# Sample-side streaming attention: unroll the batch-group loop on every engine and carry the chunk pipeline across group boundaries

A Trainium2 kernel in raw Bass, reviewed for correctness before it was run.

## The reference

~~~python
import math
import jax, jax.numpy as jnp
from jax import lax
import numpy as np
D_MODEL = 2048
BATCH = 1
SEQ = 512
DEPTH = 1
DEC_BATCH = 8
DEC_SEQ = 8
PAST_LEN = 4096
PAGE_SIZE = 128
D_HEAD = 128
H_SB = 4
H_DSA = 6
KV_DSA = 2
H_NSA = 6
KV_NSA = 2
G_DSA = H_DSA // KV_DSA
G_NSA = H_NSA // KV_NSA
D_MIX = (H_SB + H_DSA + H_NSA) * D_HEAD
IDX_HEADS = 4
IDX_DIM = 64
DSA_TOPK = 256
CMP_BLOCK = 32
SLC_BLOCK = 64
SLC_TOPN = 16
WINDOW = 512
NUM_BUCKETS = 32
MAX_DISTANCE = 1024
Q_BLOCK = 128
EPS = 1e-6
NEG = -1e30
POS_PAD = 1 << 30
SPLITS = (
    ('sb_q', (H_SB, D_HEAD)), ('sb_k', (H_SB, D_HEAD)), ('sb_v', (H_SB, D_HEAD)), ('sb_g', (H_SB * D_HEAD,)),
    ('dsa_q', (H_DSA, D_HEAD)), ('dsa_k', (KV_DSA, D_HEAD)), ('dsa_v', (KV_DSA, D_HEAD)), ('dsa_g', (H_DSA * D_HEAD,)),
    ('idx_q', (IDX_HEADS, IDX_DIM)), ('idx_k', (IDX_DIM,)), ('idx_w', (IDX_HEADS,)),
    ('nsa_q', (H_NSA, D_HEAD)), ('nsa_kc', (KV_NSA, D_HEAD)), ('nsa_vc', (KV_NSA, D_HEAD)),
    ('nsa_ks', (KV_NSA, D_HEAD)), ('nsa_vs', (KV_NSA, D_HEAD)), ('nsa_kw', (KV_NSA, D_HEAD)),
    ('nsa_vw', (KV_NSA, D_HEAD)), ('nsa_g', (H_NSA * D_HEAD,)), ('nsa_bg', (3, H_NSA)),
)
D_IN = sum(math.prod(s) for _, s in SPLITS)
QUERY_KEYS = ('sb_q', 'sb_g', 'dsa_q', 'dsa_g', 'idx_q', 'idx_w', 'nsa_q', 'nsa_g', 'nsa_bg')
kernel_name = 'hybrid_stickbreak_dsa_nsa_step'
def rmsnorm(x, g):
    xf = x.astype(jnp.float32)
    y = xf * lax.rsqrt(jnp.mean(xf * xf, axis=-1, keepdims=True) + EPS)
    return (y * g.astype(jnp.float32)).astype(x.dtype)
def masked_softmax(logits, mask):
    logits = jnp.where(mask, logits.astype(jnp.float32), NEG)
    m = jnp.max(logits, axis=-1, keepdims=True)
    e = jnp.where(mask, jnp.exp(logits - m), 0.0)
    return e / jnp.maximum(jnp.sum(e, axis=-1, keepdims=True), 1e-30)
def t5_bucket(dist):
    n = jnp.maximum(dist, 0)
    exact = NUM_BUCKETS // 2
    nf = jnp.maximum(n, 1).astype(jnp.float32)
    large = exact + (jnp.log(nf / exact) / math.log(MAX_DISTANCE / exact) * (NUM_BUCKETS - exact)).astype(jnp.int32)
    large = jnp.minimum(large, NUM_BUCKETS - 1)
    return jnp.where(n < exact, n, large)
def grouped_bias(table, dist, n_kv):
    b = table[t5_bucket(dist)]
    tq, l, h = b.shape
    return b.reshape(tq, l, n_kv, h // n_kv).transpose(0, 2, 3, 1)[None]
def project(h, w_in):
    bsz, t = h.shape[:2]
    p = h @ w_in
    out, off = {}, 0
    for name, shape in SPLITS:
        width = math.prod(shape)
        out[name] = p[..., off:off + width].reshape(bsz, t, *shape)
        off += width
    return out
def compress(kv, pe, w1, w2):
    bsz, l = kv.shape[:2]
    nc = l // CMP_BLOCK
    blk = kv[:, :nc * CMP_BLOCK].reshape(bsz, nc, CMP_BLOCK, 2, KV_NSA, D_HEAD) + pe
    blk = blk.transpose(0, 1, 3, 4, 2, 5).reshape(bsz, nc, 2, KV_NSA, CMP_BLOCK * D_HEAD)
    hid = jax.nn.silu(jnp.einsum('bcpki,pkie->bcpke', blk, w1))
    return jnp.einsum('bcpke,pkef->bcpkf', hid, w2)
def stick_breaking(q, k, v, q_pos, k_pos):
    z = jnp.einsum('bqhd,bkhd->bhqk', q, k).astype(jnp.float32) * (D_HEAD ** -0.5)
    causal = k_pos[None, :] < q_pos[:, None]
    log_keep = jnp.where(causal, jax.nn.log_sigmoid(-z), 0.0)
    log_after = lax.cumsum(log_keep, axis=3, reverse=True) - log_keep
    a = jnp.where(causal, jnp.exp(jax.nn.log_sigmoid(z) + log_after), 0.0)
    return jnp.einsum('bhqk,bkhd->bqhd', a.astype(v.dtype), v)
def dsa_attention(q, iq, iw, k, v, ik, q_pos, k_pos, table):
    bsz, tq = q.shape[:2]
    l = k.shape[1]
    top = min(DSA_TOPK, l // 4)
    s = jnp.einsum('bqhi,bki->bqhk', iq, ik)
    score = jnp.einsum('bqhk,bqh->bqk', jax.nn.relu(s), iw).astype(jnp.float32)
    causal = k_pos[None, :] <= q_pos[:, None]
    score = jnp.where(causal[None], score, -jnp.inf)
    vals, idx = lax.top_k(score, top)
    valid = jnp.isfinite(vals)
    k_sel = jax.vmap(lambda a, i: a[i])(k, idx)
    v_sel = jax.vmap(lambda a, i: a[i])(v, idx)
    pos_sel = k_pos[idx]
    qg = q.reshape(bsz, tq, KV_DSA, G_DSA, D_HEAD)
    logits = jnp.einsum('bqkgd,bqskd->bqkgs', qg, k_sel).astype(jnp.float32) * (D_HEAD ** -0.5)
    bias = table[t5_bucket(q_pos[None, :, None] - pos_sel)]
    bias = bias.reshape(bsz, tq, top, KV_DSA, G_DSA).transpose(0, 1, 3, 4, 2)
    p = masked_softmax(logits + bias, valid[:, :, None, None, :])
    o = jnp.einsum('bqkgs,bqskd->bqkgd', p.astype(v.dtype), v_sel)
    return o.reshape(bsz, tq, H_DSA, D_HEAD)
def nsa_attention(q, gates, cmp_k, cmp_v, slc_k, slc_v, win_k, win_v, q_pos, k_pos, win_pos, table):
    bsz, tq = q.shape[:2]
    l = slc_k.shape[1]
    nc = cmp_k.shape[1]
    scale = D_HEAD ** -0.5
    dt = q.dtype
    qg = q.reshape(bsz, tq, KV_NSA, G_NSA, D_HEAD)
    cmp_end = k_pos[CMP_BLOCK - 1::CMP_BLOCK]
    lc = jnp.einsum('bqkgd,bckd->bqkgc', qg, cmp_k).astype(jnp.float32) * scale
    lc = lc + grouped_bias(table, q_pos[:, None] - cmp_end[None, :], KV_NSA)
    pc = masked_softmax(lc, (cmp_end[None, :] <= q_pos[:, None])[None, :, None, None, :])
    o_cmp = jnp.einsum('bqkgc,bckd->bqkgd', pc.astype(dt), cmp_v)
    ns = -(-l // SLC_BLOCK)
    imp = jnp.sum(pc, axis=3)
    imp = jnp.pad(imp, ((0, 0), (0, 0), (0, 0), (0, 2 * ns - nc))).reshape(bsz, tq, KV_NSA, ns, 2).sum(-1)
    blk = jnp.arange(ns, dtype=jnp.int32)[None, :]
    q_blk = (q_pos // SLC_BLOCK)[:, None]
    adm = (blk <= q_blk)[None, :, None, :]
    forced = ((blk == 0) | (blk == q_blk) | (blk == q_blk - 1))[None, :, None, :]
    score = jnp.where(adm, jnp.where(forced, 1e4, imp), -jnp.inf)
    n_sel = min(SLC_TOPN, ns)
    vals, sel = lax.top_k(score, n_sel)
    sel_ok = jnp.isfinite(vals)
    pad = ns * SLC_BLOCK - l
    def blocks(a):
        a = jnp.pad(a, ((0, 0), (0, pad), (0, 0), (0, 0)))
        return a.reshape(bsz, ns, SLC_BLOCK, KV_NSA, D_HEAD).transpose(0, 3, 1, 2, 4)
    bi = jnp.arange(bsz)[:, None, None, None]
    hi = jnp.arange(KV_NSA)[None, None, :, None]
    ks = blocks(slc_k)[bi, hi, sel]
    vs = blocks(slc_v)[bi, hi, sel]
    pos_blk = jnp.pad(k_pos, (0, pad), constant_values=POS_PAD).reshape(ns, SLC_BLOCK)[sel]
    ok = (pos_blk <= q_pos[None, :, None, None, None]) & sel_ok[..., None]
    ls = jnp.einsum('bqkgd,bqknsd->bqkgns', qg, ks).astype(jnp.float32) * scale
    tbl = table.reshape(NUM_BUCKETS, KV_NSA, G_NSA).transpose(1, 0, 2)
    bs = tbl[jnp.arange(KV_NSA)[None, None, :, None, None], t5_bucket(q_pos[None, :, None, None, None] - pos_blk)]
    bs = jnp.moveaxis(bs, -1, 3)
    ls = (ls + bs).reshape(bsz, tq, KV_NSA, G_NSA, n_sel * SLC_BLOCK)
    ps = masked_softmax(ls, ok.reshape(bsz, tq, KV_NSA, 1, n_sel * SLC_BLOCK))
    o_slc = jnp.einsum('bqkgs,bqksd->bqkgd', ps.astype(dt), vs.reshape(bsz, tq, KV_NSA, n_sel * SLC_BLOCK, D_HEAD))
    lw = jnp.einsum('bqkgd,bwkd->bqkgw', qg, win_k).astype(jnp.float32) * scale
    lw = lw + grouped_bias(table, q_pos[:, None] - win_pos[None, :], KV_NSA)
    wmask = (win_pos[None, :] <= q_pos[:, None]) & (q_pos[:, None] - win_pos[None, :] < WINDOW)
    pw = masked_softmax(lw, wmask[None, :, None, None, :])
    o_win = jnp.einsum('bqkgw,bwkd->bqkgd', pw.astype(dt), win_v)
    g = jax.nn.sigmoid(gates.astype(jnp.float32)).astype(dt).reshape(bsz, tq, 3, KV_NSA, G_NSA, 1)
    o = g[:, :, 0] * o_cmp + g[:, :, 1] * o_slc + g[:, :, 2] * o_win
    return o.reshape(bsz, tq, H_NSA, D_HEAD)
def build_keys(sb_kv, dsa_kv, idx_k, nsa_kv, pe, w1, w2):
    cmp = compress(nsa_kv[:, :, :2], pe, w1, w2)
    return dict(sb_k=sb_kv[:, :, 0], sb_v=sb_kv[:, :, 1], dsa_k=dsa_kv[:, :, 0], dsa_v=dsa_kv[:, :, 1],
                idx_k=idx_k, cmp_k=cmp[:, :, 0], cmp_v=cmp[:, :, 1], slc_k=nsa_kv[:, :, 2], slc_v=nsa_kv[:, :, 3])
def mix(qd, q_pos, kd, k_pos, win_kv, win_pos, rel_bias):
    bsz, tq = qd['sb_g'].shape[:2]
    o_sb = stick_breaking(qd['sb_q'], kd['sb_k'], kd['sb_v'], q_pos, k_pos)
    o_dsa = dsa_attention(qd['dsa_q'], qd['idx_q'], qd['idx_w'], kd['dsa_k'], kd['dsa_v'], kd['idx_k'],
                          q_pos, k_pos, rel_bias[:, :H_DSA])
    o_nsa = nsa_attention(qd['nsa_q'], qd['nsa_bg'], kd['cmp_k'], kd['cmp_v'], kd['slc_k'], kd['slc_v'],
                          win_kv[:, :, 0], win_kv[:, :, 1], q_pos, k_pos, win_pos, rel_bias[:, H_DSA:])
    return jnp.concatenate([
        o_sb.reshape(bsz, tq, -1) * jax.nn.silu(qd['sb_g']),
        o_dsa.reshape(bsz, tq, -1) * jax.nn.silu(qd['dsa_g']),
        o_nsa.reshape(bsz, tq, -1) * jax.nn.silu(qd['nsa_g']),
    ], axis=-1)
def new_rows(p):
    sb = jnp.stack([p['sb_k'], p['sb_v']], axis=2)
    dsa = jnp.stack([p['dsa_k'], p['dsa_v']], axis=2)
    nsa = jnp.stack([p['nsa_kc'], p['nsa_vc'], p['nsa_ks'], p['nsa_vs']], axis=2)
    win = jnp.stack([p['nsa_kw'], p['nsa_vw']], axis=2)
    return sb, dsa, p['idx_k'], nsa, win
def prompt_layer(x, w_in, w_out, g_pre, g_post, pe, w1, w2, rel_bias):
    bsz, s, _ = x.shape
    p = project(rmsnorm(x, g_pre), w_in)
    sb, dsa, idx, nsa, win = new_rows(p)
    kd = build_keys(sb, dsa, idx, nsa, pe, w1, w2)
    k_pos = jnp.arange(s, dtype=jnp.int32)
    win_pad = jnp.pad(win, ((0, 0), (WINDOW, 0), (0, 0), (0, 0), (0, 0)))
    nq = s // Q_BLOCK
    qblocks = {n: jnp.swapaxes(p[n].reshape(bsz, nq, Q_BLOCK, *p[n].shape[2:]), 0, 1) for n in QUERY_KEYS}
    def block(args):
        qd, start = args
        q_pos = start + jnp.arange(Q_BLOCK, dtype=jnp.int32)
        win_blk = lax.dynamic_slice_in_dim(win_pad, start, WINDOW + Q_BLOCK, axis=1)
        win_pos = start - WINDOW + jnp.arange(WINDOW + Q_BLOCK, dtype=jnp.int32)
        return mix(qd, q_pos, kd, k_pos, win_blk, win_pos, rel_bias)
    o = lax.map(block, (qblocks, jnp.arange(nq, dtype=jnp.int32) * Q_BLOCK))
    o = jnp.swapaxes(o, 0, 1).reshape(bsz, s, D_MIX)
    y = x + rmsnorm(o @ w_out, g_post)
    return y, (sb, dsa, idx, nsa, win[:, s - min(WINDOW, s):])
def sample_layer(x, c_sb, c_dsa, c_idx, c_nsa, s_win, page_table, w_in, w_out, g_pre, g_post, pe, w1, w2, rel_bias):
    bsz, t, _ = x.shape
    p = project(rmsnorm(x, g_pre), w_in)
    sb, dsa, idx, nsa, win = new_rows(p)
    def with_past(cache, new):
        past = cache[page_table].reshape(bsz, -1, *cache.shape[2:])
        return jnp.concatenate([past, new.astype(past.dtype)], axis=1)
    kd = build_keys(with_past(c_sb, sb), with_past(c_dsa, dsa), with_past(c_idx, idx), with_past(c_nsa, nsa), pe, w1, w2)
    past_len = page_table.shape[1] * PAGE_SIZE
    k_pos = jnp.arange(past_len + t, dtype=jnp.int32)
    q_pos = past_len + jnp.arange(t, dtype=jnp.int32)
    win_all = jnp.concatenate([s_win, win.astype(s_win.dtype)], axis=1)
    win_pos = past_len - s_win.shape[1] + jnp.arange(win_all.shape[1], dtype=jnp.int32)
    o = mix(p, q_pos, kd, k_pos, win_all, win_pos, rel_bias)
    y = x + rmsnorm(o @ w_out, g_post)
    keep = min(WINDOW, past_len + t)
    return y, (sb, dsa, idx, nsa, win_all[:, win_all.shape[1] - keep:])
def setup_inputs(seed: int = 0) -> dict:
    key = jax.random.key(seed)
    ks = jax.random.split(key, 18)
    n_pages = PAST_LEN // PAGE_SIZE
    n_pool = (DEC_BATCH * n_pages * 5) // 4
    win_keep = min(WINDOW, PAST_LEN)
    nrm = jax.random.normal
    f32 = jnp.float32
    page_table = jax.random.permutation(ks[7], n_pool)[:DEC_BATCH * n_pages].reshape(DEC_BATCH, n_pages).astype(jnp.int32)
    return {
        'x_prompt': nrm(ks[0], (BATCH, SEQ, D_MODEL), f32),
        'x_sample': nrm(ks[1], (DEC_BATCH, DEC_SEQ, D_MODEL), f32),
        'cache_sb_kv': nrm(ks[2], (DEPTH, n_pool, PAGE_SIZE, 2, H_SB, D_HEAD), f32),
        'cache_dsa_kv': nrm(ks[3], (DEPTH, n_pool, PAGE_SIZE, 2, KV_DSA, D_HEAD), f32),
        'cache_dsa_idx': nrm(ks[4], (DEPTH, n_pool, PAGE_SIZE, IDX_DIM), f32),
        'cache_nsa_kv': nrm(ks[5], (DEPTH, n_pool, PAGE_SIZE, 4, KV_NSA, D_HEAD), f32),
        'state_nsa_win': nrm(ks[6], (DEPTH, DEC_BATCH, win_keep, 2, KV_NSA, D_HEAD), f32),
        'page_table': page_table,
        'w_in': nrm(ks[8], (DEPTH, D_MODEL, D_IN), f32) * D_MODEL ** -0.5,
        'w_out': nrm(ks[9], (DEPTH, D_MIX, D_MODEL), f32) * D_MIX ** -0.5,
        'norm_pre': 1.0 + 0.1 * nrm(ks[10], (DEPTH, D_MODEL), f32),
        'norm_post': 1.0 + 0.1 * nrm(ks[11], (DEPTH, D_MODEL), f32),
        'cmp_pe': 0.5 * nrm(ks[12], (DEPTH, CMP_BLOCK, 2, KV_NSA, D_HEAD), f32),
        'cmp_w1': nrm(ks[13], (DEPTH, 2, KV_NSA, CMP_BLOCK * D_HEAD, D_HEAD), f32) * (CMP_BLOCK * D_HEAD) ** -0.5,
        'cmp_w2': nrm(ks[14], (DEPTH, 2, KV_NSA, D_HEAD, D_HEAD), f32) * D_HEAD ** -0.5,
        'rel_bias': 0.5 * nrm(ks[15], (NUM_BUCKETS, H_DSA + H_NSA), f32),
    }
def reference(x_prompt, x_sample, cache_sb_kv, cache_dsa_kv, cache_dsa_idx, cache_nsa_kv, state_nsa_win,
              page_table, w_in, w_out, norm_pre, norm_post, cmp_pe, cmp_w1, cmp_w2, rel_bias):
    hp, hs = x_prompt, x_sample
    rows_p, rows_s = [], []
    for l in range(DEPTH):
        hp, rp = prompt_layer(hp, w_in[l], w_out[l], norm_pre[l], norm_post[l],
                              cmp_pe[l], cmp_w1[l], cmp_w2[l], rel_bias)
        hs, rs = sample_layer(hs, cache_sb_kv[l], cache_dsa_kv[l], cache_dsa_idx[l], cache_nsa_kv[l],
                              state_nsa_win[l], page_table, w_in[l], w_out[l], norm_pre[l], norm_post[l],
                              cmp_pe[l], cmp_w1[l], cmp_w2[l], rel_bias)
        rows_p.append(rp)
        rows_s.append(rs)
    sb_p = jnp.stack([r[0] for r in rows_p])
    sb_s = jnp.stack([r[0] for r in rows_s])
    dsa_p = jnp.stack([r[1] for r in rows_p])
    dsa_s = jnp.stack([r[1] for r in rows_s])
    idx_p = jnp.stack([r[2] for r in rows_p])
    idx_s = jnp.stack([r[2] for r in rows_s])
    nsa_p = jnp.stack([r[3] for r in rows_p])
    nsa_s = jnp.stack([r[3] for r in rows_s])
    win_p = jnp.stack([r[4] for r in rows_p])
    win_s = jnp.stack([r[4] for r in rows_s])
    return (hp, hs, sb_p, sb_s, dsa_p, dsa_s, idx_p, idx_s, nsa_p, nsa_s, win_p, win_s)
_drawn_inputs = setup_inputs
def setup_inputs(seed=0):
    import zlib
    import numpy as np
    out = dict(_drawn_inputs(seed))
    spreads = {}
    factors = {}
    for name, (base, spread) in spreads.items():
        noise = np.random.default_rng([zlib.crc32(name.encode()), seed]).standard_normal(out[name].shape)
        drawn = base * np.exp(spread * noise) if base else spread * noise
        out[name] = __import__('jax').numpy.asarray(drawn.astype(out[name].dtype))
    for name, factor in factors.items():
        out[name] = (out[name] * factor).astype(out[name].dtype)
    return out
~~~

## The kernel before

This version passed the check below.

Parts that the change does not touch are left out, as marked.

~~~python
import math
from contextlib import ExitStack
import numpy as np
import concourse.bass as bass
from concourse import mybir
F32 = mybir.dt.float32
BF16 = mybir.dt.bfloat16
F32R = mybir.dt.float32r
I32 = mybir.dt.int32
ALU = mybir.AluOpType
ACT = mybir.ActivationFunctionType
AX = mybir.AxisListType
P = 128
D = 2048
SEQ = 512
NB, NT = 8, 8
NS = NB * NT
PAST = 4096
NPG = PAST // P
KEYS = PAST + NT
DH = 128
NBUCK = 32
HB = 12
WIN = 512
CMPB, SLCB = 32, 64
NC = PAST // CMPB
NSB = 65
TOPK_S, TOPK_P = 256, 128
SLC_TOPN = 16
EPS = 1e-6
NEG = -1e30
GONE = -3e38
SCALE = DH ** -0.5
DIN = 7510
KT_IN = D // P
TOK = SEQ + NS
CH = 512
NCH = PAST // CH
PPC = CH // P
SB_Q, SB_K, SB_V, SB_G = 0, 512, 1024, 1536
DSA_Q, DSA_K, DSA_V, DSA_G = 2048, 2816, 3072, 3328
IDX_Q, IDX_K, IDX_W = 4096, 4352, 4416
NSA_Q, NSA_KC, NSA_KS, NSA_VS, NSA_KW, NSA_VW, NSA_G, NSA_BG = 4420, 5188, 5700, 5956, 6212, 6468, 6724, 7492
DMAX = PAST + NT - 1
LINE = DMAX + P
XW = SEQ + P
XL = XW + P - 1
C_ID = 0
C_NM = C_ID + P
C_STRICT = C_NM + NT
C_WM = C_STRICT + NT
C_SELI = C_WM + NT
C_SELG = C_SELI + 2 * NS
C_KEPT = C_SELG + 4 * P
C_SELE = C_KEPT
C_SELD = C_SELE + 4 * P
C_PM = C_SELD + 4 * P
C_CM = C_PM + XW
C_TRI = C_CM + 4 * 16
C_END = C_TRI + P
# ... lines 61 to 100 left out
class Scope:
# ... lines 102 to 104 left out
    def sb(self, name, shape, dt=F32):
        return self.ctx.enter_context(self.nc.sbuf_tensor(f"{self.tag}_{name}", shape, dt))
    def ps(self, name, shape, dt=F32):
        return self.ctx.enter_context(self.nc.psum_tensor(f"{self.tag}_{name}", shape, dt))
    def sem(self, name):
        self.sems.append(self.nc.alloc_semaphore(f"{self.tag}_{name}"))
# ... lines 111 to 236 left out
def project_in(nc, io, h_hi, h_lo):
    with ExitStack() as ctx:
        s = Scope(nc, ctx, "proj")
        Q = KT_IN // 4
# ... lines 241 to 253 left out
        assert whole % 2 == 0
        def wait_used(eng, q, n):
            if q < 3:
                eng.wait_ge(w_used, n * 3 + q + 1)
            else:
                eng.wait_ge(summed, n * 5 + 5)
        @block.sync
        def _(sp):
# ... lines 262 to 295 left out
        def _(pe):
            pe.nop().then_inc(w_used, 3)
            pe.nop().then_inc(summed, 5)
            def chunk(n, width):
                for q in range(4):
                    pe.wait_ge(lo_made, n * 4 + q + 5)
                    for m in range(5):
# ... lines 303 to 312 left out
                        elif m == 4:
                            last.then_inc(w_used, 1)
            with pe.Fori(0, whole) as n:
                chunk(n, CH)
            chunk(whole, tail)
        @block.scalar
        def _(act):
# ... lines 320 to 322 left out
            def store(u, n, fills, col, width):
# ... lines 324 to 330 left out
                act.dma_start(io.proj[SEQ:TOK, col], out[u][0:NS, 4, 0:width]).then_inc(out_stored[u], 16)
            with act.Fori(0, whole // 2) as i:
                for u in range(2):
                    store(u, i * 2 + u, i, bass.ds((i * 2 + u) * CH, CH), CH)
# ... lines 335 to 349 left out
def prepare(nc, io, kept):
    with ExitStack() as ctx:
# ... lines 352 to 403 left out
        def _(pe):
            pe.wait_ge(new_in, 16)
            cols = [c for c, _, _ in items] + idx_cols
            for i, c in enumerate(cols):
                last = pe.transpose(tp[i // 8][:, i % 8, :], new[:, c:c + DH], kept.ident[0:NS, 0:NS])
                if i % 8 == 7 or i == total - 1:
                    last.then_inc(turned, 1)
        @block.vector
# ... lines 412 to 416 left out
def page_numbers(nc, io, table, first, count, engine=mybir.EngineType.SP):
    _, pages = nc.values_load_multi_w_load_instructions(table[0:1, bass.ds(first, count)], engines=(engine,),
                                                        min_val=0, max_val=io.n_pool - 1)
    return pages
def load_pages(sp, pages, to, cache, col, width, sem):
    for p, page in enumerate(pages):
        src = cache[bass.ds(page, 1), :, col:col + width].rearrange("o p c -> (o p) c")
        sp.dma_start(to[:, p], src).then_inc(sem, 16)
def compress(nc, io, kept):
    with ExitStack() as ctx:
        s = Scope(nc, ctx, "cmp")
        SLOTS = 4
        CREDIT = 4 * (SLOTS - 1)
        FEW = 32
# ... lines 431 to 455 left out
        def _(sp):
# ... lines 457 to 459 left out
            for a in range(4):
                sp.dma_start(w1[:, a], io.cmp_w1[a]).then_inc(w_in, 16)
            with sp.Fori(0, NB * NCH // SLOTS) as i:
                for u in range(SLOTS):
                    if u == 0:
# ... lines 465 to 504 left out
        def _(pe):
# ... lines 506 to 529 left out
            hidden(pe, NC, 9)
            with pe.Fori(0, NB - 1) as b:
                turns(b + 1, range(2))
                outputs(pe, b + 1, NC)
                turns(b + 1, range(2, NCH))
                hidden(pe, NC, b * 8 + 17)
            outputs(pe, NB, NC)
        def copy_part(eng, a, unit, at, last_mlp):
            eng.wait_ge(turned, unit * 4 + a + 1 + CREDIT)
            eng.wait_ge(hid_summed, last_mlp)
            copy = eng.copy if a % 2 else eng.tensor_copy
            copy(xT[:, a, at], tp[a][:]).then_inc(x_copied[a], 1)
        @block.vector
        def _(dve):
# ... lines 544 to 568 left out
            copies(0, range(NCH))
            with dve.Fori(0, NB - 1) as b:
                activate(b + 1, NC)
                copies(b + 1, range(NCH))
            activate(NB, NC)
        @block.scalar
        def _(act):
# ... lines 576 to 579 left out
            def exps(n, blocks):
                act.wait_ge(hid_summed, n + 2)
                if not isinstance(n, int) or n:
                    act.wait_ge(hid_done, n)
                for a in range(4):
# ... lines 585 to 607 left out
            exps(1, NC)
            with act.Fori(0, NB - 1) as b:
                copies(b + 1, range(2))
                keep(b)
# ... lines 612 to 614 left out
def index_scores(nc, io, kept):
    with ExitStack() as ctx:
# ... lines 617 to 629 left out
        def numbers(engine, half, i, u):
            return page_numbers(nc, io, kept.by_chunk, i * (2 * NB * PPC) + (u * NB + half * 4) * PPC, 4 * PPC, engine)
        def load(eng, pages, b, i, u):
            eng.wait_ge(turned, i * (2 * NB) + u * NB + b + 1)
            load_pages(eng, pages[b % 4 * PPC:(b % 4 + 1) * PPC], rows[u][:, b], io.idx_cache, 0, 64, rows_in[u][b])
        @block.sync
        def _(sp):
            with sp.Fori(0, NCH // 2) as i:
                for u in range(2):
                    pages = numbers(mybir.EngineType.SP, 0, i, u)
# ... lines 640 to 642 left out
        def _(pe):
# ... lines 644 to 656 left out
            def chunk(u, fills, c):
                for b in range(NB):
# ... lines 659 to 662 left out
                    last.then_inc(turned, 1)
                    if b == 1 or b == 5:
                        pe.wait_ge(weighted, c * 2 + b // 4 + 1)
                    if b:
# ... lines 667 to 671 left out
                add_up(1, c)
            with pe.Fori(0, NCH // 2) as i:
                for u in range(2):
                    chunk(u, i, i * 2 + u)
# ... lines 676 to 684 left out
            for g in range(2):
                pe.wait_ge(weighted, NCH * 2 + g + 3)
                pe.matmul(total[:, 0:NT], seli[g], relu[g][:, 0:NT], start=(g == 0), stop=(g == 1)).then_inc(summed, 1)
        def copy_keys(eng, n, b):
            eng.wait_ge(turned, n + 1 + 2 * NB)
            eng.wait_ge(multiplied, n + 1)
            copy = eng.copy if b % 2 else eng.tensor_copy
            copy(kT[b % 2][:], tp[b % 2][:]).then_inc(copied_by[b % 2], 1)
        @block.vector
        def _(dve):
            dve.nop().then_inc(even_copied, 1)
            dve.nop().then_inc(weighted, 2)
            def weigh(g, c, width):
                dve.wait_ge(multiplied, c * NB + 4 * g + 4 + 2)
                dve.wait_ge(summed, c * 2 + g + 1)
                dve.tensor_scalar(relu[g][:, 0:width], sp_[g][:, 0:width], 0.0, kept.w_idx[:, g:g + 1], ALU.max, ALU.mult).then_inc(weighted, 1)
            with dve.Fori(0, NCH) as c:
                for b in range(NB):
                    if b % 2 == 0:
# ... lines 704 to 712 left out
        def _(act):
# ... lines 714 to 721 left out
            def chunk(c, at, ahead=None):
# ... lines 723 to 729 left out
                act.copy(kept.scores[:, at], total[:]).then_inc(total_copied, 1)
            with act.Fori(0, NCH // 2 - 1) as i:
                for u in range(2):
                    chunk(i * 2 + u, bass.ds((i * 2 + u) * CH, CH), (i + 1, u))
            for c in range(NCH - 2, NCH):
                chunk(c, slice(c * CH, (c + 1) * CH))
def stream(nc, io, kept, tag, *, cache, col, proj_v, heads, per, q, k_new, select=None, dropped_keys=None, bias=None,
           new_biases=(), head0, state=None, gate=None, add=False, stick=False):
    groups = NB // per
    stride = P // per
# ... lines 740 to 743 left out
    SLOTS = 2 if stick or nch == 1 else 4
    per_bank = CH // width
    with ExitStack() as ctx:
        s = Scope(nc, ctx, tag)
        if stick:
            RING = 6
# ... lines 750 to 757 left out
        KTS = 2 * per
# ... lines 759 to 764 left out
        acc = s.sb("acc", [P, groups, width])
        if stick:
            soft = [s.sb(f"soft{i}", [P, CH]) for i in range(2)]
            soft_new = s.sb("soft_new", [P, groups, NT])
            top8 = s.sb("top8", [NS, 8])
        else:
            nstep = s.sb("nstep", [P, groups, nch + 1])
            nmax = s.sb("nmax", [P, groups, nch + 1])
            shrink = s.sb("shrink", [P, groups, nch + 1])
            share = s.sb("share", [P, groups, nch + 1])
            sums = s.sb("sums", [P, groups, nch + 1])
            rcp = s.sb("rcp", [P, groups])
        if select is not None:
            sel_now = s.sb("sel_now", [select.shape[0], P], BF16)
        tp = [s.ps(f"tp{i}", [P, CH]) for i in range(2)]
        sc = [s.ps(f"sc{i}", [P, CH]) for i in range(2)]
        sc_new = s.ps("sc_new", [P, groups, NT])
        qp = s.ps("qp", [P, PPC, P])
        pv = [s.ps(f"pv{i}", [P, CH]) for i in range(2)]
        if stick:
            ring_in = [s.sem(f"k_in{i}") for i in range(RING)]
            v_in = [[s.sem(f"v_in{i}_{b}") for b in range(per)] for i in range(SLOTS)]
        else:
            k_in = v_in = [[s.sem(f"k_in{i}_{b}") for b in range(per)] for i in range(SLOTS)]
        small_in, bias_in, zeroed, staged = s.sem("small_in"), s.sem("bias_in"), s.sem("zeroed"), s.sem("staged")
        k_turned, kT_copied, scored, sc_read = s.sem("k_turned"), s.sem("kT_copied"), s.sem("scored"), s.sem("sc_read")
        maxed, probs, probs_turned, pT_copied, v_used, acc_done = (
            s.sem("maxed"), s.sem("probs"), s.sem("probs_turned"), s.sem("pT_copied"), s.sem("v_used"), s.sem("acc_done"))
        new_scored, new_prob, new_turned, new_copied, new_summed, new_acc = (
            s.sem("new_scored"), s.sem("new_prob"), s.sem("new_turned"), s.sem("new_copied"), s.sem("new_summed"), s.sem("new_acc"))
        step_dve, step_act, acc_ready, acc_turned, out_done, shrunk = (
            s.sem("step_dve"), s.sem("step_act"), s.sem("acc_ready"), s.sem("acc_turned"), s.sem("out_done"), s.sem("shrunk"))
        later_in = s.sem("later_in")
        if stick:
            soft_step, soft_done, top_step = s.sem("soft_step"), s.sem("soft_done"), s.sem("top_step")
        block = ctx.enter_context(nc.Block())
        def each_group(eng, body, unroll=False):
            if nch == 1 or unroll:
                for g in range(groups):
                    body(g)
            else:
                with eng.Fori(0, groups) as g:
                    body(g)
        def slot(g, c):
            return (c % SLOTS, g * (nch // SLOTS) + c // SLOTS + 1) if nch > 1 else (g % SLOTS, g // SLOTS + 1)
        def parity(g, c):
            return c % 2 if nch > 1 else g % 2
        def before(g, c):
            return (g, c - 1) if c else (g - 1, 0) if nch == 1 and g else None
        def ends(g):
            return nch > 1 or g == groups - 1
        def data(c):
            return nch - 1 - c if stick else c
        def load_biases(eng, biases, sem):
            for to, first in biases:
                for b in range(per):
                    for t in range(NT):
                        eng.dma_start(to[b * stride + t:b * stride + t + 41:8, :],
                                      io.line[first:first + 6, NT - 1 - t:NT - 1 - t + KEYS]).then_inc(sem, 16)
        def mask_new(to):
            return nc.vector.tensor_tensor(to[:, PAST:], to[:, PAST:], kept.consts[:, C_NM:C_NM + NT], ALU.add)
        @block.sync
        def _(sp):
            sp.dma_start(v_new, io.proj[SEQ:TOK, proj_v:proj_v + width].rearrange("(b t) c -> t b c", t=NT)).then_inc(small_in, 16)
            def new_values_used(i):
                if i == SLOTS - 1:
                    sp.wait_ge(new_summed, 1)
            def rows_of(g):
                for c in range(nch):
                    n = c + g * nch
                    i, _ = slot(g, c)
                    new_values_used(i)
                    if state is None and c % 2 == 0:
                        pages = page_numbers(nc, io, kept.paired, g * (2 * NPG) + c * (2 * PPC), 4 * PPC)
                    for b in range(per):
                        sp.wait_ge(v_used, n * per + b + 1)
                        if state is not None:
                            sp.dma_start(rows[i][:, b], state[g * per + b].rearrange("(m p) c -> p m c", p=P)).then_inc(k_in[i][b], 64)
                        else:
                            first = (c % 2 * per + b) * PPC
                            load_pages(sp, pages[first:first + PPC], rows[i][:, b], cache, col, 2 * width, k_in[i][b])
            def pages_of(g, c):
                return page_numbers(nc, io, kept.by_chunk, g * (per * PPC) + data(c) * (NB * PPC), per * PPC)
            def keys_of(g, c, pages, batches):
                n = c + g * nch
                for b in batches:
                    m = n * per + b
# ... lines 852 to 875 left out
            else:
                each_group(sp, rows_of)
            if new_biases[1:]:
                sp.wait_ge(zeroed, 3)
                load_biases(sp, new_biases[1:], later_in)
        @block.gpsimd
        def _(pool):
# ... lines 883 to 887 left out
            def stage(g):
                pool.wait_ge(scored, g * nch * items + KTS)
                pool.tensor_copy(q_now[:], q[:, bass.ds(g * per, per)]).then_inc(staged, 1)
                if select is not None:
                    pool.tensor_copy(sel_now[:], select[:, bass.ds(g * P, P)]).then_inc(staged, 1)
            each_group(pool, stage)
        @block.tensor
        def _(pe):
# ... lines 896 to 916 left out
            def score(g, c, h):
                n = c + g * nch
                to = sc[parity(g, c)]
                if h == 0:
# ... lines 921 to 923 left out
                    if select is not None:
                        pe.matmul(to[:], sel_now[:], dropped_keys(data(c)), start=True, stop=False, skip_group_check=True)
                pe.wait_ge(kT_copied, n * items + (h + 1) * per + 2)
                for b in range(per):
                    last = pe.matmul(to[b * stride:(b + 1) * stride, :], q_now[:, b, h, :], kT[(h * per + b) % KTS][:],
                                     start=(select is None and h == 0), stop=(h == heads - 1), skip_group_check=True,
                                     tile_position=(0, b * stride))
                last.then_inc(scored, per)
# ... lines 932 to 938 left out
            def values(g, c):
# ... lines 940 to 942 left out
                pe.wait_ge(pT_copied, n + 2)
                if c == 0 or nch == 1:
                    pe.wait_ge(new_acc, 2)
                pe.wait_ge(acc_done, n + 1)
                for p in range(PPC):
                    for b in range(per):
                        if stick and p == 0:
                            pe.wait_ge(v_in[i][b], filled * 64)
                        last = pe.matmul(pv[at][b * stride:(b + 1) * stride, 0:width], pT[at][:, p, b * stride:(b + 1) * stride],
# ... lines 952 to 954 left out
            for g in range(groups):
                if select is not None:
                    pe.matmul(sc_new[:, g, :], select[:, g * P:(g + 1) * P], dropped_keys(None), start=True, stop=False, skip_group_check=True)
                for j in range(items):
                    b, h = divmod(j, heads)
                    gb = g * per + b
                    last = pe.matmul(sc_new[b * stride:(b + 1) * stride, g, :], q[:, gb, h, :], k_new[:, h, gb * NT:(gb + 1) * NT],
                                     start=(select is None and h == 0), stop=(h == heads - 1), skip_group_check=True,
                                     tile_position=(0, b * stride))
            last.then_inc(new_scored, 1)
            pe.wait_ge(new_prob, groups if not stick else 1)
            for g in range(groups):
                last = pe.transpose(qp[:, g, :], prob_new[:, g, :], kept.ident)
            last.then_inc(new_turned, 1)
            pe.wait_ge(new_copied, 1)
            pe.wait_ge(small_in, 16)
            for g in range(groups):
                at = g % per_bank * width
                for b in range(per):
                    last = pe.matmul(pv[g // per_bank][b * stride:(b + 1) * stride, at:at + width], pT_new[:, g, b * stride:(b + 1) * stride],
                                     v_new[:, g * per + b, :], start=True, stop=True, skip_group_check=True, tile_position=(0, b * stride))
            last.then_inc(new_summed, 1)
            def group(g):
                for c in range(nch):
                    for h in range(heads + 1):
                        if h < heads:
                            for b in range(per):
                                turn(g, c, h * per + b)
                        if h == heads and before(g, c):
                            turn_probs(*before(g, c))
                        if h:
                            score(g, c, h - 1)
                    if before(g, c):
                        values(*before(g, c))
                if ends(g):
                    turn_probs(g, nch - 1)
                    values(g, nch - 1)
            each_group(pe, group, unroll=stick)
            pe.wait_ge(acc_ready, 1)
            for g in range(groups):
                for h in range(heads):
                    i = g * heads + h
                    last = pe.transpose(tp[i // 4][:, i % 4 * P:(i % 4 + 1) * P], acc[:, g, h * DH:(h + 1) * DH], kept.ident)
            last.then_inc(acc_turned, 1)
        @block.scalar
        def _(act):
            act.preload_act_table_set("natural_log_exp_and_others")
            act.nop().then_inc(kT_copied, 2)
            act.nop().then_inc(probs, 2)
            if not stick:
                act.wait_ge(zeroed, len(new_biases[:1]) + 1)
                load_biases(act, new_biases[:1], bias_in)
                act.wait_ge(maxed, 1)
                for g in range(groups):
                    act.activation(prob_new[:, g, 0:NT], log_new[:, g, :], ACT.Exp, bias=nmax[:, g, 0:1],
                                   accum_out=sums[:, g, 0:1]).then_inc(new_prob, 1)
            else:
                act.wait_ge(new_scored, 1)
                act.activation(soft_new[:], sc_new[:], ACT.Abs).then_inc(step_act, 1)
                act.wait_ge(step_act, 1)
                act.activation(soft_new[:], soft_new[:], ACT.Exp, scale=-1.0).then_inc(step_act, 1)
                act.wait_ge(step_act, 2)
                act.activation(soft_new[:], soft_new[:], ACT.Ln, bias=1.0).then_inc(step_act, 1)
                act.wait_ge(step_dve, 2 + groups + 1)
                act.wait_ge(zeroed, 1)
                act.activation(prob_new[:, :, 0:NT], log_new[:], ACT.Exp).then_inc(step_act, 1)
            def copy_key(g, c, j):
                n = c + g * nch
                act.wait_ge(k_turned, n * items + j + 1 + SLOTS * items)
                act.wait_ge(scored, n * items + (j // per + 1) * per)
                act.copy(kT[j % KTS][:], tp[j % 2][:]).then_inc(kT_copied, 1)
            def exps(g, c):
                n = c + g * nch
                act.wait_ge(maxed, n + 2)
# ... lines 1029 to 1048 left out
            when = {0: 0, 1: 1, 2: 2, 3: 8} if stick else {0: 1}
            def group(g):
                for c in range(nch):
                    for j in range(items):
                        copy_key(g, c, j)
                        for part, after in when.items():
                            if before(g, c) and after == j:
                                soften(g, c - 1, part) if stick else exps(*before(g, c))
                for part in when if ends(g) else ():
                    soften(g, nch - 1, part) if stick else exps(g, nch - 1)
            each_group(act, group)
            if not stick:
                for g in range(groups):
                    act.activation(share[:, g, :], nmax[:, g, :], ACT.Exp, bias=nmax[:, g, nch:nch + 1], scale=-1.0).then_inc(step_act, 1)
        @block.vector
        def _(dve):
# ... lines 1065 to 1082 left out
            else:
                for i in range(2):
                    if i == 0 and new_biases:
                        dve.wait_ge(bias_in, 16 * per * NT)
                        mask_new(bias).then_inc(step_dve, 1)
                    elif i == 0 and nch == 1:
                        dve.tensor_tensor(bias[:, 0:NT], bias[:, 0:NT], kept.consts[:, C_WM:C_WM + NT], ALU.add).then_inc(step_dve, 1)
                    else:
# ... lines 1091 to 1143 left out
                else:
                    dve.wait_ge(shrunk, n + 1)
                    by = shrink[:, bass.ds(g, 1), c + 1:c + 2].rearrange("p o k -> p (o k)")
                    dve.scalar_tensor_tensor(to, to, by, new, ALU.mult, ALU.add).then_inc(acc_done, 1)
            def best(steps):
                for i in steps:
                    if i:
                        dve.wait_ge(top_step, i)
                    if i % 2 == 0:
                        dve.max(top8[:], kept.scores[:]).then_inc(top_step, 1)
                    else:
                        dve.match_replace(kept.scores[:], top8[:], kept.scores[:], GONE).then_inc(top_step, 1)
            def group(g):
                for c in range(nch):
                    if not stick:
                        if before(g, c):
                            copy_probs(*before(g, c))
                        limit(g, c)
                        if before(g, c):
                            add_up(*before(g, c))
                    else:
                        first = (g * nch + c) * 4
                        if c:
                            sum_back(g, c - 1)
                        best([first])
                        if c:
                            copy_probs(g, c - 1)
                        best([first + 1])
                        if c:
                            add_up(g, c - 1)
                        best([first + 2, first + 3])
                if stick:
                    sum_back(g, nch - 1)
                if ends(g):
                    copy_probs(g, nch - 1)
                    add_up(g, nch - 1)
            each_group(dve, group, unroll=stick)
            if stick:
                dve.wait_ge(top_step, TOPK_S // 4)
                dve.tensor_scalar(kept.drop[:], kept.scores[:], GONE / 2, NEG, ALU.is_gt, ALU.mult)
                dve.wait_ge(acc_done, groups * nch + 2)
                dve.nop().then_inc(acc_ready, 1)
            else:
                k = groups * nch + 3
                dve.wait_ge(step_act, groups)
                dve.wait_ge(probs, groups * nch + 2)
                dve.wait_ge(new_prob, groups)
                dve.tensor_tensor(sums[:], sums[:], share[:], ALU.mult).then_inc(step_dve, 1)
                dve.wait_ge(step_dve, k + 1)
                dve.tensor_reduce(rcp[:], sums[:], AX.X, ALU.add).then_inc(step_dve, 1)
                dve.wait_ge(step_dve, k + 2)
                dve.tensor_scalar(rcp[:], rcp[:], 1e-30, None, ALU.max).then_inc(step_dve, 1)
                dve.wait_ge(step_dve, k + 3)
                dve.reciprocal(rcp[:], rcp[:]).then_inc(step_dve, 1)
                dve.wait_ge(step_dve, k + 4)
                if gate is not None:
                    dve.tensor_tensor(rcp[:], rcp[:], kept.gates[:, :, gate], ALU.mult).then_inc(step_dve, 1)
                    dve.wait_ge(step_dve, k + 5)
                dve.wait_ge(acc_done, groups * nch + 2)
                dve.tensor_tensor(acc[:], acc[:], rcp[:].unsqueeze(2).to_broadcast([P, groups, width]), ALU.mult).then_inc(acc_ready, 1)
            dve.wait_ge(acc_turned, 1)
            each = (stride // heads) // NT if stick else 3
            for g in range(groups):
                for h in range(heads):
                    i = g * heads + h
                    n = each * NT
                    got = tp[i // 4][:, i % 4 * P:(i % 4 + 1) * P].rearrange("p (b r) -> p b r", b=per)[:, :, h * n:(h + 1) * n]
                    got = got.rearrange("p b (j t) -> p b j t", t=NT)
                    to = kept.oTs[:, head0 + h * each:head0 + (h + 1) * each, g * per * NT:(g + 1) * per * NT].rearrange("p j (b t) -> p b j t", t=NT)
                    if add:
                        last = dve.tensor_tensor(to, to, got, ALU.add)
                    else:
                        last = dve.tensor_copy(to, got)
# ... lines 1217 to 1223 left out
def dsa_sample(nc, io, kept):
    def keys(c):
        return kept.drop[:, PAST:KEYS] if c is None else kept.drop[:, c * CH:(c + 1) * CH]
    stream(nc, io, kept, "dsa", cache=io.dsa_cache, col=0, proj_v=DSA_V, heads=2, per=2, q=kept.q_dsa, k_new=kept.k_dsa,
           select=kept.sel_d, dropped_keys=keys, bias=kept.bias_dsa, new_biases=((kept.bias_dsa, 0), (kept.bias_nsa, 6)), head0=4)
# ... lines 1229 to 1318 left out
def slc_sample(nc, io, kept):
    def keys(c):
        if c is None:
            return kept.drop_blk[:, NSB - 1:NSB].to_broadcast([P, NT])
        return kept.drop_blk[:, c * 8:(c + 1) * 8].unsqueeze(2).to_broadcast([P, 8, SLCB])
    stream(nc, io, kept, "slc", cache=io.nsa_cache, col=512, proj_v=NSA_VS, heads=2, per=2, q=kept.q_nsa, k_new=kept.k_slc,
           select=kept.sel_e, dropped_keys=keys, bias=kept.bias_nsa, head0=10, gate=1, add=True)
# ... lines 1326 to 1450 left out
class Links:
    def __init__(self, sem):
        self.sem, self.n = sem, 0
    def step(self, ins):
        self.n += 1
        ins.then_inc(self.sem, 1)
        return self.n
def prompt_attention(nc, io, kept, keep):
    units = []
# ... lines 1460 to 1466 left out
    for h in range(6):
        for i in range(4):
            units.append(Unit("slc", 10 + h, i, 10 + h, 6 + h // 3, 6 + h // 3, 6 + h, 6 + h, True, False))
            units.append(Unit("win", 10 + h, i, 10 + h, 8 + h // 3, 8 + h // 3, 6 + h, 12 + h, False, False))
            units.append(Unit("cmp", 10 + h, i, 10 + h, h // 3, h // 3, 6 + h, h, False, True))
    N = len(units)
    for u, x in enumerate(units):
        x.u = u
    outs = [x.u for x in units if x.last and x.tile == 3]
    with ExitStack() as ctx:
        s = Scope(nc, ctx, "pa")
        L = [s.sb(f"logits{i}", [P, XW]) for i in range(4)]
# ... lines 1479 to 1493 left out
        def view(x):
            if x.kind == "cmp":
                return L[x.u % 4][:, 0:x.blocks]
            return L[x.u % 4][:, x.off:x.off + x.w]
        def all_of(x):
            return L[x.u % 4][:, 0:XW] if x.kind == "win" else view(x)
        @block.tensor
        def _(pe):
            def score(x):
# ... lines 1503 to 1505 left out
                if x.kind == "cmp":
                    pe.matmul(sc[x.u % 2][:, 0:x.blocks], q, kept.cmp_kp[:, x.k, 0:x.blocks], start=True, stop=True).then_inc(scored, 1)
                    return
                dropping = x.kind == "dsa" and x.tile > 0
                if dropping:
                    pe.wait_ge(dropped, 3)
                    pe.matmul(sc[x.u % 2][:, 0:x.w], kept.ident_b[:], kept.dropp[:, x.tile, 0:x.w], start=True, stop=False)
                pe.matmul(sc[x.u % 2][:, 0:x.w], q, kept.kT[:, x.k, 0:x.w], start=not dropping, stop=True).then_inc(scored, 1)
            def turn(x):
# ... lines 1515 to 1526 left out
            def product(x):
                pe.wait_ge(copied[x.u % 2], x.u // 2 + 1)
                if x.tile == 0 and x.first and x.out >= 2:
                    pe.wait_ge(out_done, x.out - 1)
                to = ov[x.out % 2][:, x.tile, :]
                if x.kind == "cmp":
                    last = pe.matmul(to, kept.cmp_vp[0:x.blocks, x.v, :], pT[x.u % 2][0:x.blocks, 0, :], start=False, stop=True, skip_group_check=True)
                else:
                    for j in range(x.tile + 1):
                        last = pe.matmul(to, kept.v[:, j, x.v * DH:(x.v + 1) * DH], pT[x.u % 2][:, j, :],
                                         start=(x.first and j == 0), stop=(x.last and j == x.tile), skip_group_check=True)
                last.then_inc(multiplied, 1)
            pe.wait_ge(cleared, 4)
            for u in range(N + 3):
# ... lines 1541 to 1544 left out
                if u >= 3:
                    product(units[u - 3])
        def copy(eng, x):
            eng.wait_ge(turned, x.u + 1)
            if x.u >= 2:
                eng.wait_ge(multiplied, x.u - 1)
            do = eng.copy if x.u % 2 else eng.tensor_copy
            n = 1 if x.kind == "cmp" else x.tile + 1
            rows = x.blocks if x.kind == "cmp" else P
            do(pT[x.u % 2][0:rows, 0:n, :], tp[x.u % 2][0:rows, 0:n, :]).then_inc(copied[x.u % 2], 1)
        @block.gpsimd
        def _(pool):
# ... lines 1557 to 1559 left out
            def normalise(x):
                if x.kind == "stick":
                    return
                pool.wait_ge(rcp_ready, x.u - n_stick + 1)
                v = view(x)
                pool.tensor_scalar(v, v, rcp[:, x.u:x.u + 1], 1.0, ALU.mult, ALU.mult).then_inc(ready, 1)
            for u in range(N + 1):
                if u < N and units[u].kind == "win":
                    pool.wait_ge(turned, u - 3)
                    x = units[u]
# ... lines 1570 to 1574 left out
        def _(act):
            act.preload_act_table_set("natural_log_exp_and_others")
            chain = Links(soft_act)
            def exp(x):
                if x.kind == "stick":
# ... lines 1580 to 1585 left out
                    chain.step(act.activation(t, t, ACT.Ln, bias=1.0))
                    return
                act.wait_ge(maxed, x.u - n_stick + 1)
                act.activation(all_of(x), all_of(x), ACT.Exp, bias=nmax[:, x.u:x.u + 1], accum_out=sums[:, x.u:x.u + 1]).then_inc(exped, 1)
# ... lines 1590 to 1592 left out
            for u in range(N + 3):
                if 1 <= u <= n_stick:
                    exp_stick(units[u - 1])
                if u < N:
                    exp(units[u])
                if 2 <= u < N + 2 and u % 2:
                    copy(act, units[u - 2])
        @block.vector
        def _(dve):
# ... lines 1602 to 1604 left out
            def add(x):
# ... lines 1606 to 1608 left out
                if x.kind == "stick":
# ... lines 1610 to 1621 left out
                    dve.nop().then_inc(added, 1)
                    return
                dve.wait_ge(scored, x.u + 1)
                if x.kind == "cmp":
# ... lines 1626 to 1633 left out
            def invert(x):
                dve.wait_ge(exped, x.u + 1)
                if x.kind == "stick":
                    d = view(x)[:, x.w - P:x.w]
                    dve.tensor_tensor(d, d, tri, ALU.mult).then_inc(ready_stick, 1)
                    return
                r = rcp[:, x.u:x.u + 1]
                if x.kind == "cmp" and x.tile == 0:
                    v = view(x)
                    cm = kept.pmask[:, C_CM - C_PM:C_CM - C_PM + x.blocks]
# ... lines 1644 to 1817 left out
def program(nc, io):
    with ExitStack() as ctx:
# ... lines 1820 to 1829 left out
        with nc.sbuf_tensor("h_hi", [P, KT_IN, TOK], F32R) as h_hi, nc.sbuf_tensor("h_lo", [P, KT_IN, TOK], F32R) as h_lo:
# ... lines 1831 to 1835 left out
        with ExitStack() as sample_ctx:
# ... lines 1837 to 1839 left out
            with nc.sbuf_tensor("cmp_k", [P, NB, 2, NC], F32) as kept.cmp_k, nc.sbuf_tensor("cmp_v", [P, NB, 2, DH], F32) as kept.cmp_v:
# ... lines 1841 to 1844 left out
            with nc.sbuf_tensor("scores", [NS, KEYS], F32) as kept.scores:
# ... lines 1846 to 1848 left out
            with nc.sbuf_tensor("bias_dsa", [P, KEYS], F32) as bias_dsa:
# ... lines 1850 to 1859 left out
_INS = ['x_prompt', 'x_sample', 'cache_sb_kv', 'cache_dsa_kv', 'cache_dsa_idx', 'cache_nsa_kv', 'state_nsa_win', 'page_table',
        'w_in', 'w_out', 'norm_pre', 'norm_post', 'cmp_pe', 'cmp_w1', 'cmp_w2', 'rel_bias']
_OUTS = [(1, SEQ, D), (NB, NT, D), (1, 1, SEQ, 2, 4, DH), (1, NB, NT, 2, 4, DH), (1, 1, SEQ, 2, 2, DH), (1, NB, NT, 2, 2, DH),
         (1, 1, SEQ, 64), (1, NB, NT, 64), (1, 1, SEQ, 4, 2, DH), (1, NB, NT, 4, 2, DH),
         (1, 1, WIN, 2, 2, DH), (1, NB, WIN, 2, 2, DH)]
def describe(nc, shapes):
    def inp(name, shape, dt=F32):
        return nc.dram_tensor(f"in_{name}_dram", shape, dt, kind="ExternalInput").ap()
# ... lines 1868 to 1887 left out
    io.line = nc.dram_tensor("bias_line", [HB, LINE], F32).ap()
    io.lines = nc.dram_tensor("bias_lines", [P, HB, XL], F32).ap()
    io.proj = nc.dram_tensor("proj", [TOK, DIN], F32).ap()
    outs = [nc.dram_tensor(f"out_{i}_dram", shape, F32, kind="ExternalOutput").ap() for i, shape in enumerate(_OUTS)]
# ... lines 1892 to 1915 left out
~~~

## The change

The streaming attention stage walks the past keys chunk by chunk for each group of batches, and its pipeline drained at the end of every group. The change unrolls the group loop on all engines, so that group and chunk numbers are plain integers. It makes `before` return the last chunk of the previous group and `ends` true only for the last group. The probability transpose, the value product and the accumulation of a group's last chunk should then overlap with the key transposes and scores of the next group.

~~~diff
--- before.py
+++ after.py
@@ -797,23 +797,19 @@
         later_in = s.sem("later_in")
         if stick:
             soft_step, soft_done, top_step = s.sem("soft_step"), s.sem("soft_done"), s.sem("top_step")
         block = ctx.enter_context(nc.Block())
-        def each_group(eng, body, unroll=False):
-            if nch == 1 or unroll:
-                for g in range(groups):
-                    body(g)
-            else:
-                with eng.Fori(0, groups) as g:
-                    body(g)
+        def each_group(eng, body):
+            for g in range(groups):
+                body(g)
         def slot(g, c):
             return (c % SLOTS, g * (nch // SLOTS) + c // SLOTS + 1) if nch > 1 else (g % SLOTS, g // SLOTS + 1)
         def parity(g, c):
             return c % 2 if nch > 1 else g % 2
         def before(g, c):
-            return (g, c - 1) if c else (g - 1, 0) if nch == 1 and g else None
+            return (g, c - 1) if c else (g - 1, nch - 1) if g else None
         def ends(g):
-            return nch > 1 or g == groups - 1
+            return g == groups - 1
         def data(c):
             return nch - 1 - c if stick else c
         def load_biases(eng, biases, sem):
             for to, first in biases:
@@ -988,9 +984,9 @@
                         values(*before(g, c))
                 if ends(g):
                     turn_probs(g, nch - 1)
                     values(g, nch - 1)
-            each_group(pe, group, unroll=stick)
+            each_group(pe, group)
             pe.wait_ge(acc_ready, 1)
             for g in range(groups):
                 for h in range(heads):
                     i = g * heads + h
@@ -1176,9 +1172,9 @@
                     sum_back(g, nch - 1)
                 if ends(g):
                     copy_probs(g, nch - 1)
                     add_up(g, nch - 1)
-            each_group(dve, group, unroll=stick)
+            each_group(dve, group)
             if stick:
                 dve.wait_ge(top_step, TOPK_S // 4)
                 dve.tensor_scalar(kept.drop[:], kept.scores[:], GONE / 2, NEG, ALU.is_gt, ALU.mult)
                 dve.wait_ge(acc_done, groups * nch + 2)
~~~

## The check

The check is the build for the chip, then a run in the instruction-level simulator with its race detector on. The run must end, and the outputs must be finite and agree with the reference within bounds. The ways it can end:

A. it passes
B. a data race: two accesses to the same memory (SBUF, PSUM or DRAM) that nothing orders, a PSUM bank conflict among them
C. a semaphore race: a wait that different increments can meet, or an increment or clear that is not ordered with a wait and can change what the wait sees
D. deadlock or hang: instructions wait on each other for ever, whether the build finds the cycle, the simulator stops, or the run times out
E. NaN or inf turns up in an output or on the way
F. wrong values: finite, but they differ from the reference by more than the check allows
G. a read of memory that was never written or still holds another tile's data, or an access out of bounds
H. the build refuses the kernel: no space, an operand or instruction that the hardware rules do not allow, or a check of the builder such as low-precision accumulation
I. the chip stops the program with an error

## The review, before the run

`before` and `ends` are shared by PE, ACT and DVE, so each consumer must follow the new schedule. The cases are the window (`nch == 1`), dsa and slc (`nch` 8, `per=2`, 4 groups), and stick.

**Window.** `before(g, 0)` was `(g-1, 0)` and is now `(g-1, nch-1)`, which is the same. `ends` is also unchanged. Safe.

**dsa and slc.**
- PE uses `turn_probs(*before(g, c))` and `values(*before(g, c))`.
- ACT uses `exps(*before(g, c))`.
- DVE uses `copy_probs(*before(g, c))`, `limit`, then `add_up(*before(g, c))`.
- All three move (g, 7) into (g+1, 0), and the last group drains it. Counts run on `n = c + g * nch`, so each chunk is still handled once.
- `q_now` is restaged only after `scored` reaches `g * nch * items + KTS`, which means all scores of the previous group. The late value product does not read `q_now`. Safe.

**stick, group count.** Four heads of eight tokens fill a stride of 32 rows, so `per` is 4 and `groups` is 2. `TOPK_S // 4` = 64 steps confirms it: 2 groups × 8 chunks × 4.

**stick, ACT.** At (1, 0), `before` is now true and the call is `soften(g, c - 1, part)`, that is `soften(1, -1, part)`. If it indexes like its neighbours, `n` is -1 + 8 = 7 and `-1 % 2` is 1, the same as for (0, 7). The call looks odd but should resolve to the right chunk.

**stick, PE.** At (1, 0) it runs `turn_probs(0, 7)` and then `values(0, 7)`, which waits `pe.wait_ge(pT_copied, n + 2)` with n = 7, so 9.

**stick, DVE (least trusted).** This branch does not use `before`. It guards with `if c:` and calls `copy_probs(g, c - 1)` and `add_up(g, c - 1)`. The group's last chunk was handled only by the tail `if ends(g): copy_probs(g, nch - 1); add_up(g, nch - 1)`.
- `ends(0)` is now false, so the tail is skipped for group 0.
- At (1, 0) `c` is 0, so nothing picks the chunk up there.
- `sum_back(0, 7)` still runs, because it sits under `if stick`. `copy_probs(0, 7)` and `add_up(0, 7)` are issued nowhere.

**Counts.**
- The wait form `n + 2` implies an initial credit of 1 on `pT_copied`. DVE copies chunks 0 to 6 of group 0, so the semaphore stands at 8 and PE needs 9.
- PE blocks in `values(0, 7)`, before the key transposes of (1, 1).
- ACT enters chunk 1 of group 1 and blocks in `copy_key(1, 1, 0)` on `k_turned`, so `soften(1, 0, ·)` never runs.
- DVE reaches `sum_back(1, 0)`, which needs that soften. Even past it, `copy_probs(1, 0)` needs the transpose of n = 8, which PE has not issued.
- All three engines wait on each other for ever.
- The closing wait is also out of reach. `dve.wait_ge(acc_done, groups * nch + 2)` asks for 18, while 15 `add_up` calls on an initial 2 give 17.

**Why not another failure first.** The missing chunk would give wrong sums if the run ended, but it cannot end. Up to the block, buffer reuse is guarded by the same counts as before, so a race report earlier is unlikely. Unrolling SP multiplies the `page_numbers` calls (16 per dsa or slc stage instead of 4). Register pressure could make the build refuse, but the old loop body already held several 16-value loads in a row, so reuse seems to work.

Chances: A 2%, B 2%, C 2%, D 87%, E 1%, F 2%, G 1%, H 3%, I 0%.

Forecast: D

## The result

The version deadlocked.

~~~text
DeadlockException: Deadlock detected!
simulate(): machine quiescent with 7 timeline(s) still parked — deadlock:
  core 0 I-11296: parked on SemWait { wait: SyncWait { sync_type: semaphore, id: 125, ant_name: Some("sb_pT_copied"), wait_mode: sem_ge_imm, wait_value: Some(9), wait_reg: None }, receive_overhead_ns: 12 }
  core 0 I-12804: parked on SemWait { wait: SyncWait { sync_type: semaphore, id: 118, ant_name: Some("sb_k_turned"), wait_mode: sem_ge_imm, wait_value: Some(177), wait_reg: None }, receive_overhead_ns: 4 }
  core 0 I-13420: parked on SemWait { wait: SyncWait { sync_type: semaphore, id: 141, ant_name: Some("sb_soft_step"), wait_mode: sem_ge_imm, wait_value: Some(27), wait_reg: None }, receive_overhead_ns: 7 }
  core 0 I-13422: parked on DeviceAcquire { device: Engine { engine: DVE, component: WAIT_STAGE }, role: OTHER, parts: DeviceParts { mask: 65535, mode: 0 } }
  core 0 I-13424: parked on DeviceAcquire { device: Engine { engine: DVE, component: WAIT_STAGE }, role: OTHER, parts: DeviceParts { mask: 65535, mode: 0 } }
  core 0 I-13622: parked on SemWait { wait: SyncWait { sync_type: semaphore, id: 96, ant_name: Some("barrier_Pool_Activation_PE_DVE_SP_gather"), wait_mode: sem_ge_imm, wait_value: Some(4), wait_reg: None }, receive_overhead_ns: 8 }
  core 0 I-32679: parked on SemWait { wait: SyncWait { sync_type: semaphore, id: 126, ant_name: Some("sb_v_used"), wait_mode: sem_ge_imm, wait_value: Some(37), wait_reg: None }, receive_overhead_ns: 0 }
  Core 0: PE waits for DVE, DVE waits for ACT, ACT waits for PE.
  The program has branches, so an instruction said to be still to come may never run.
  Core 0: PE is stuck at I-11296 (EventSemaphore, just before kernel.py:947): sb_pT_copied (Sem125) is 8 and must be >= 9. DVE I-13432 (TensorCopy, kernel.py:1131) would add 1, but comes 7 instructions after I-13420, where DVE is stuck; 7 more instructions would add to it.
  Core 0: DVE is stuck at I-13420 (TensorScalarPtr, kernel.py:1119): sb_soft_step (Sem141) is 24 and must be >= 27. ACT I-12808 (Activation, kernel.py:1035) would add 1, but comes 3 instructions after I-12804, where ACT is stuck; 23 more instructions would add to it.
  Core 0: ACT is stuck at I-12804 (EventSemaphore, just before kernel.py:1021): sb_k_turned (Sem118) is 176 and must be >= 177. PE I-11321 (Matmult, kernel.py:911) would add 1, but comes 21 instructions after I-11296, where PE is stuck; 111 more instructions would add to it.
[cut]
~~~

## The repair

A later version passed the same check. Against the failing version:

~~~diff
--- before.py
+++ after.py
@@ -1043,19 +1043,19 @@
                     act.wait_ge(soft_done, n + 2)
                     act.activation(prob[at][:], prob[at][:], ACT.Exp).then_inc(probs, 1)
             when = {0: 0, 1: 1, 2: 2, 3: 8} if stick else {0: 1}
             def group(g):
                 for c in range(nch):
                     for j in range(items):
                         copy_key(g, c, j)
                         for part, after in when.items():
                             if before(g, c) and after == j:
-                                soften(g, c - 1, part) if stick else exps(*before(g, c))
+                                soften(*before(g, c), part) if stick else exps(*before(g, c))
                 for part in when if ends(g) else ():
                     soften(g, nch - 1, part) if stick else exps(g, nch - 1)
             each_group(act, group)
             if not stick:
                 for g in range(groups):
                     act.activation(share[:, g, :], nmax[:, g, :], ACT.Exp, bias=nmax[:, g, nch:nch + 1], scale=-1.0).then_inc(step_act, 1)
         @block.vector
         def _(dve):
             dve.nop().then_inc(pT_copied, 1)
@@ -1153,28 +1153,28 @@
                 for c in range(nch):
                     if not stick:
                         if before(g, c):
                             copy_probs(*before(g, c))
                         limit(g, c)
                         if before(g, c):
                             add_up(*before(g, c))
                     else:
                         first = (g * nch + c) * 4
-                        if c:
-                            sum_back(g, c - 1)
+                        if before(g, c):
+                            sum_back(*before(g, c))
                         best([first])
-                        if c:
-                            copy_probs(g, c - 1)
+                        if before(g, c):
+                            copy_probs(*before(g, c))
                         best([first + 1])
-                        if c:
-                            add_up(g, c - 1)
+                        if before(g, c):
+                            add_up(*before(g, c))
                         best([first + 2, first + 3])
-                if stick:
+                if stick and ends(g):
                     sum_back(g, nch - 1)
                 if ends(g):
                     copy_probs(g, nch - 1)
                     add_up(g, nch - 1)
             each_group(dve, group)
             if stick:
                 dve.wait_ge(top_step, TOPK_S // 4)
                 dve.tensor_scalar(kept.drop[:], kept.scores[:], GONE / 2, NEG, ALU.is_gt, ALU.mult)
                 dve.wait_ge(acc_done, groups * nch + 2)
~~~

## Which parts matter

Each of these was run through the same check:

- only the part of the repair at lines 1052 to 1052 (from `soften(g, c - 1, part) if stick else exps(*before(g, c))`) of the failing version: deadlocked, as before
- only the part of the repair at lines 1162 to 1171 (from `if c:`) of the failing version: passed the check

## Why

The change made `ends` read `return g == groups - 1` and made `before(g, 0)` return the last chunk of the previous group. PE and ACT ask both helpers. The stick path on DVE asks `ends` for its tail but does not ask `before`: it guards with `if c:` and calls `copy_probs(g, c - 1)` and `add_up(g, c - 1)`. A group's last chunk was served by the tail under `if ends(g):`, which now skips group 0. So `copy_probs(0, 7)` and `add_up(0, 7)` are issued nowhere. `sum_back(0, 7)` still runs under `if stick:`.

The counts follow. `dve.nop().then_inc(pT_copied, 1)` gives one credit and chunks 0 to 6 give seven, so the semaphore is 8. The wait `pe.wait_ge(pT_copied, n + 2)` for n = 7 needs 9, as the tool says.

The three engines in code order:

- PE: in group 1, chunk 0, the wait in `values(0, 7)` (I-11296) stands before the key transposes of chunk 1 (I-11321). PE waits for DVE's copy.
- ACT: in group 1, chunk 1, `copy_key(1, 1, 0)` (I-12804) stands before the softening of chunk (1, 0) (I-12808). With 16 items and 2 slots the wait is 9·16 + 0 + 1 + 32 = 177; nine chunks of transposes give 176. ACT waits for PE.
- DVE: in group 1, chunk 1, the wait I-13420 stands before the copy I-13432. The value 24 fits three steps for each of eight chunks, and 27 fits chunk (1, 0), so this is `sum_back(1, 0)`. DVE waits for ACT.

The tool's remaining counts show which engine owes work. `sb_k_turned` can reach 176 + 1 + 111 = 288 = 32 + 16·16, and `sb_soft_step` 24 + 1 + 23 = 48 = 16·3, so both cover all 16 chunks. `sb_pT_copied` can reach only 8 + 1 + 7 = 16, while PE's last chunk (n = 15) needs 17. One copy is missing from the program, so the cycle is more than a bad order.

SP, parked on `sb_v_used` at 37, is a follower: 37 fits the first value load of n = 9, which waits for a slot that `values(0, 7)` should release.

The repair at lines 1162 to 1171 replaces the three `if c:` guards by `before(g, c)` and limits the tail `sum_back` to `ends(g)`. Chunk (0, 7) is then summed, copied and accumulated in group 1, chunk 0, where PE expects it, and `sb_pT_copied` reaches 17. This part alone passed, values included, so it is a cure. The `if stick and ends(g):` line belongs with it by the code: without it `sum_back(0, 7)` would be issued twice (not run).

The ACT line `soften(*before(g, c), part)` has nothing to do with the failure. Alone it deadlocked as before, and without it the kernel passed, so `soften(1, -1, part)` serves chunk (0, 7) well enough.

The unrolling through `each_group` and the new `before` and `ends` stay in the passing version. The single lines within 1162 to 1171 were not run apart, so which subset would suffice is not settled by a run. The bodies of `soften`, `sum_back` and `copy_probs` are not printed in full; their counts are inferred from the tool's numbers.

## On a chip

It would very likely hang there too: the increment that PE waits for comes from an instruction that DVE cannot reach, and the whole program has one copy too few in any case. This rests on the code and the tool's counts, and on the Trainium skill's page on debugging hangs, which names unsatisfiable semaphore waits as a cause of kernel hangs; no chip run is shown.

## The review in hindsight

The review forecast D and named the place. The deciding step was to take the two changed helpers and ask each engine whether it uses them: "This branch does not use `before`. It guards with `if c:`". Applying `ends(0)` false then left `copy_probs(0, 7)` and `add_up(0, 7)` without a caller.

The numbers it derived match the tool: 8 against 9 on `pT_copied`, ACT at `copy_key(1, 1, 0)` and DVE at `sum_back(1, 0)`. Its reading that `soften(1, -1, part)` resolves to the right chunk is borne out by the run that passed with that line unrepaired.

The claim that "`copy_probs(1, 0)` needs the transpose of n = 8" rests on a body that is left out, but the forecast did not depend on it. The closing `acc_done` count of 17 against 18 was never reached in the run and stays an inference from the code.

## What to carry to other kernels

When a shared schedule helper changes meaning, list every branch on every engine that handles the same work item and check that each one asks the helper or was changed with it. Pay special attention to branches that carry a private copy of the old condition, such as `if c:`. Then count, for each semaphore, all increments the whole program can issue against its largest wait: here 16 against 17 showed work that no branch issues. An index that looks odd, such as -1, may be harmless, while a condition that looks ordinary may drop work.
